# A change to a kernel

A Trainium2 kernel in Tile. Each change is traced through the code before it is run; then its result is given, and at the end why.

## The inputs

From the reference program:

~~~python
D_MODEL = 1024
BATCH = 1
SEQ = 512
DEPTH = 1
GRID_W = 64
N_HEADS = 16
HEAD_DIM = D_MODEL // N_HEADS
ATTN_WIDTH = N_HEADS * HEAD_DIM
WIN_ROWS = 8
WIN_COLS = 16
Q_COLS = 16
K_COLS = 32
N_CBLK = GRID_W // Q_COLS
LRU_WIDTH = D_MODEL
LRU_BLOCKS = 16
LRU_BLOCK = LRU_WIDTH // LRU_BLOCKS
LRU_C = 8.0
CONV_W = 4
CONV_LEFT = 2
D_FF = 2816
FFN_RES = 0.5
EPS = 1e-6
IN_WIDTH = 2 * LRU_WIDTH + 3 * ATTN_WIDTH + 2 * D_MODEL
DEPTH_2 = 2
HEAD_DIM_2 = 64
SC_WIDTH = 512
SC_TAPS = 3
DA_HEADS = 8
DA_WIDTH = DA_HEADS * HEAD_DIM_2
DA_PAIRS = ((128, 1), (512, 4), (2048, 16))
CC_WIDTH = 512
CC_TAPS = 31
SB_HEADS = 8
SB_WIDTH = SB_HEADS * HEAD_DIM_2
BLOCK_Q = 128
FFN_TAPS = 3
REL_BUCKETS = 32
REL_MAX_DIST = 2048
N_EVEN = (DEPTH_2 + 1) // 2
N_ODD = DEPTH_2 // 2
EVEN_IN = 3 * SC_WIDTH + 3 * DA_WIDTH
EVEN_MIX = SC_WIDTH + DA_WIDTH
ODD_IN = 2 * CC_WIDTH + 3 * SB_WIDTH
ODD_MIX = CC_WIDTH + SB_WIDTH
_drawn_inputs = setup_inputs
def setup_inputs(seed=0):
    out = dict(first_inputs(seed))
    for name, value in second_inputs(seed + 1).items():
        if name != "x":
            out[name + "_2"] = value
    return out
def setup_inputs(seed=0):
    import zlib
    import numpy as np
    out = dict(_drawn_inputs(seed))
    spreads = {}
    factors = {'norm_ffn1': 3.245,
     'norm_mix': 3.57,
     'q_norm': 8.0,
     'k_norm': 8.0,
     'rel_pos_bias': 14.614,
     'norm_ffn2': 13.157,
     'b_cc_2': 133.9,
     'ln_cc_b_2': 200.0,
     'b_ffn_conv_2': 123.933,
     'conv_b': 2.892,
     'norm_g_2': 18.804,
     'rel_bias_2': 63.088,
     'ln_cc_g_2': 64.0}
    for name, (base, spread) in spreads.items():
        noise = np.random.default_rng([zlib.crc32(name.encode()), seed]).standard_normal(out[name].shape)
        drawn = base * np.exp(spread * noise) if base else spread * noise
        out[name] = __import__('jax').numpy.asarray(drawn.astype(out[name].dtype))
    for name, factor in factors.items():
        out[name] = (out[name] * factor).astype(out[name].dtype)
    return out
~~~

## The kernel

This version passes the check below. Parts that the changes do not touch are left out, as marked.

~~~python
import math
from contextlib import ExitStack
import numpy as np
import concourse.bass as bass
import concourse.tile as tile
from concourse import mybir
F32 = mybir.dt.float32
F32R = mybir.dt.float32r
AF = mybir.ActivationFunctionType
ALU = mybir.AluOpType
PSUM = bass.MemoryType.PSUM
DRAM = bass.MemoryType.DRAM
P = 128
S = 512
D = 1024
KD = D // P
DFF = 2816
KF = DFF // P
EPS = 1e-6
NEG = -1.0e30
NH = 16
DH = 64
CAUSAL = [(0, n + 1) for n in range(4)]
GELU_C = math.sqrt(2.0 / math.pi)
WARM = 10
HALVES = (slice(0, S // 2), slice(S // 2, S))
WHOLE = slice(0, S)
class Split:
    def __init__(self, raw, lo):
        self.raw, self.lo, self.shape = raw, lo, raw.shape
    def __getitem__(self, i):
        return Split(self.raw[i], self.lo[i])
    def rearrange(self, *a, **kw):
        return Split(self.raw.rearrange(*a, **kw), self.lo.rearrange(*a, **kw))
class Net:
    def __init__(self, ctx, tc, ins):
        self.ctx, self.tc, self.nc, self.ins = ctx, tc, tc.nc, ins
        pool = lambda name, **kw: ctx.enter_context(tc.tile_pool(name=name, **kw))
        self.cp = pool("const", bufs=1)
# ... lines 40 to 56 left out
        self.V = self.cp.tile([P, n], F32, name="vecs")
        nc.sync.dma_start(self.V[:, 0:KD], ins["vecs"][:, 0:KD])
        self.XA = self.xp.tile([P, KD, S], F32, name="x")
        self.X = [self.XA[:, k, :] for k in range(KD)]
        self.ones = self.cp.tile([P, P], F32, name="ones")
        nc.vector.memset(self.ones, 1.0)
        self.epst = self.cp.tile([P, 1], F32, name="epst")
        nc.vector.memset(self.epst, EPS)
        self.ident = self.cp.tile([P, P], F32, name="ident")
# ... lines 66 to 70 left out
    def consts(self):
        self.nc.sync.dma_start(self.V[:, KD:], self.ins["vecs"][:, KD:])
        self.nc.sync.dma_start(self.ident, self.ins["ident"])
        self.spread = self.cp.tile([P, P], F32, name="spread")
        self.nc.vector.tensor_scalar(self.spread, self.ident, -0.5, None, ALU.mult)
    def psum(self, kind="m", bank=None):
        if kind == "o":
            self.turn = 1 - self.turn if bank is None else bank
            return self.ps[kind].tile([P, S], F32, name="pso", tag=f"o{self.turn}", bufs=1)
        return self.ps[kind].tile([P, S], F32, name=f"ps{kind}", tag=kind)
    def vec(self, name, i):
        o, n = VEC_OFF[name]
        return self.V[:, o + i : o + i + 1]
    def tmp(self, name="t", n=S, dt=F32):
        return self.tp.tile([P, n], dt, name=name, tag="t")
    def wload(self, src, alloc=None, cuts=None):
        nc = self.nc
        n = math.prod(src.shape[1:])
        src, second = (src.raw, src.lo) if isinstance(src, Split) else (src, None)
        raw = self.wp.tile([P, 1024], F32, name="raw", tag="raw", bufs=3)
        if cuts is None:
            dst = raw[:, :n]
            if len(src.shape) == 3:
                dst = dst.rearrange("p (m k) -> p m k", m=src.shape[1])
            nc.sync.dma_start(dst, src)
        if alloc is None:
            his = [self.wp.tile([P, 1024], F32R, name="whi", tag="whi", bufs=3)[:, :n]]
            los = [self.wp.tile([P, 1024], F32R, name="wlo", tag="wlo", bufs=3)[:, :n]]
        else:
            his, los = alloc()
        if cuts is not None:
            his, los = ([t[:, a:b] for a, b in zip((0,) + cuts, cuts)] for t in (his[0], los[0]))
        out, c0 = [], 0
        for hi, lo in zip(his, los):
            c = slice(c0, c0 + hi.shape[1])
            if cuts is not None:
                nc.sync.dma_start(raw[:, c], src[:, c])
                self.load_x(HALVES[0], c0 // P, c.stop // P)
            nc.scalar.copy(hi, raw[:, c])
            if second is not None:
                dst = lo
                if len(src.shape) == 3:
                    dst = dst.rearrange("p (m k) -> p m k", m=src.shape[1])
                nc.sync.dma_start(dst.bitcast(F32), second)
            else:
                nc.vector.tensor_tensor(out=lo, in0=raw[:, c], in1=hi.bitcast(F32), op=ALU.subtract)
            out += [(hi[:, f : f + P], lo[:, f : f + P]) for f in range(0, hi.shape[1], P)]
            c0 = c.stop
        return out
    def presplit(self, name):
        nc, src = self.nc, self.ins[name]
        lo = self.dp.tile(list(src.shape), F32, name=name + "_lo")
        self.ins[name] = Split(src, lo)
        for m in range(src.shape[0]):
            raw = self.wp.tile([P, 1024], F32, name="raw", tag="raw", bufs=3)
# ... lines 126 to 133 left out
    def split(self, pool, src, tag, name="sp", bufs=None, eng=None):
        nc = self.nc
        hi = pool.tile([P, S], F32R, name=name + "h", tag=tag, bufs=bufs)
        lo = pool.tile([P, S], F32R, name=name + "l", tag=tag, bufs=bufs)
        nc.scalar.copy(hi, src)
        (eng or nc.vector).tensor_tensor(out=lo, in0=src, in1=hi.bitcast(F32), op=ALU.subtract)
        return hi, lo
    def mm3(self, out, w, x, start, stop):
        nc = self.nc
        nc.tensor.matmul(out, w[0], x[0], start=start, stop=False)
        nc.tensor.matmul(out, w[1], x[0], start=False, stop=False)
        nc.tensor.matmul(out, w[0], x[1], start=False, stop=stop)
    def mmk(self, out, w, acts, ks, c, first, last):
        for k in ks:
            self.mm3(out, w[k - min(ks)], [a[:, c] for a in acts[k]], k == first, k == last)
    def proj(self, src, acts, kind="m", key=None):
        if key in self.ready:
            return self.ready.pop(key)
        ps = self.psum(kind)
        K = len(acts)
        for k0 in range(0, K, 8):
            ks = range(k0, min(K, k0 + 8))
            w = self.wload(src[:, k0 * P : ks.stop * P])
            ks = self.order or ks
            self.mmk(ps, w, acts, ks, WHOLE, ks[0] if self.order else 0, ks[-1] if self.order else K - 1)
        return ps
    def begin(self, tiles, allocs=(), before=lambda c: None, after=lambda: None, first=None):
# ... lines 161 to 178 left out
    def finish(self, src, acts, split, evac, after, pool=None, first=0):
        K = len(acts)
# ... lines 181 to 186 left out
        if pool is not None:
            n1 = (K - first) * P
            alloc = lambda: [[pool.tile([P, n1], F32R, name=nm, tag="w", bufs=2 * split)] for nm in ("oh", "ol")]
# ... lines 190 to 205 left out
    def stat(self, t, c, first, of="x", direct=False):
        nc = self.nc
        if direct:
            sq = self.tp.tile([P, S // 2], F32, name="sq", tag="sq", bufs=2)
            for h in HALVES:
                if c.start <= h.start < c.stop:
                    nc.scalar.activation(sq, t[:, h], AF.Square)
                    self.sums(sq, h, c, of)
            return
        if first and c.start == 0:
            self.acc[of] = self.tp.tile([P, S], F32, name="acc", tag="acc", bufs=1)
        acc = self.acc[of]
        if first:
            nc.scalar.activation(acc[:, c], t[:, c], AF.Square)
        else:
            sq = self.tmp("sq")
            nc.scalar.activation(sq[:, c], t[:, c], AF.Square)
            nc.vector.tensor_tensor(out=acc[:, c], in0=acc[:, c], in1=sq[:, c], op=ALU.add)
    def stat2(self, ts, c):
        nc = self.nc
        sq = [self.tp.tile([P, S // 2], F32, name="sq", tag="sq", bufs=2) for _ in ts]
        for q, t in zip(sq, ts):
            nc.scalar.activation(q, t[:, c], AF.Square)
        nc.vector.tensor_tensor(out=sq[0], in0=sq[0], in1=sq[1], op=ALU.add)
        self.sums(sq[0], c, c, "x")
    def sums(self, sq, h, c, of):
        new = (of, c.start) not in self.st
        if new:
            self.st[of, c.start] = self.psum("t")
        st = self.st[of, c.start]
        for i, b in enumerate(range(h.start // P, h.stop // P)):
            self.nc.tensor.matmul(
                st[:, b : b + 1], sq[:, i * P : (i + 1) * P], self.ones[:, 0:1], start=new and i == 0, stop=True,
                skip_group_check=True)
    def rnorm(self, of, n, R, c):
        nc = self.nc
        if of in self.acc:
            self.sums(self.acc[of][:, c], c, c, of)
            if c.stop == S:
                del self.acc[of]
        st = self.st.pop((of, c.start))
        b0, b1 = c.start // P, c.stop // P
        T = lambda nm: self.tp.tile([P, 4], F32, name=nm, tag="sm", bufs=8)[:, b0:b1]
        v, u, r, y = T("v"), T("u"), T("r"), T("y")
        nc.vector.tensor_scalar(v, st[:, b0:b1], 1.0 / n, EPS, ALU.mult, ALU.add)
        nc.scalar.activation(u, st[:, b0:b1], AF.Sqrt, bias=self.epst, scale=1.0 / n)
        nc.vector.reciprocal(r, u)
        for b in range(b1 - b0):
            i = slice(b, b + 1)
            nc.vector.scalar_tensor_tensor(y[:, i], r[:, i], v[:, i], r[:, i], ALU.mult, ALU.mult)
        nc.vector.scalar_tensor_tensor(r, y, -3.0, r, ALU.add, ALU.mult)
        bc = self.psum("t")
        for b in range(b0, b1):
            nc.tensor.matmul(
                bc[:, b * P : (b + 1) * P], r[:, b - b0 : b - b0 + 1].to_broadcast([P, P]), self.spread,
                start=b == b0, stop=True, skip_group_check=True)
        if R is not None:
            nc.scalar.copy(R[:, c], bc[:, c])
        return bc
    def new_R(self):
        return self.tp.tile([P, S], F32, name="R", tag="R", bufs=2)
    def alloc_h(self):
        self.H = [[self.hp.tile([P, S], F32R, name=n, tag="h") for n in ("hh", "hl")] for _ in range(KD)]
    def h_scaled(self, spec, k, c):
        nc = self.nc
        g = self.vec(spec[1], spec[2] + k)
        hi, lo = self.H[k]
        nc.scalar.activation(hi[:, c], self.X[k][:, c], AF.Copy, scale=g)
        nc.vector.scalar_tensor_tensor(lo[:, c], self.X[k][:, c], g, hi[:, c].bitcast(F32), ALU.mult, ALU.subtract)
    def prep(self, spec, c):
# ... lines 276 to 284 left out
        R = self.rnorm("x", D, None, c)
# ... lines 286 to 294 left out
    def load_x(self, c, k0=0, k1=KD):
        x = self.ins["x"].rearrange("k p s -> p k s")
        for k in range(k0, k1, 4):
            ks = slice(k, min(k1, k + 4))
            self.nc.sync.dma_start(self.XA[:, ks, c], x[:, ks, c])
    def first_prep(self, spec):
        for c in HALVES:
            self.load_x(c)
        self.alloc_h()
        for k in range(KD):
            self.h_scaled(spec, k, WHOLE)
        for k in range(KD):
            self.stat(self.X[k], WHOLE, k == 0)
    def updated(self, nxt, m, c, last=False):
        if nxt[0] == "end":
            return self.nc.sync.dma_start(self.out[m][:, c], self.X[m][:, c])
        if nxt[0] == "scaled":
            if m == 0 and c.start == 0:
                self.alloc_h()
            self.h_scaled(nxt, m, c)
        self.stat(self.X[m], c, m == 0, "x", last)
    def post(self, mix, gname, g0, nxt, c):
        nc = self.nc
        R = self.rnorm("mix", D, None, c)
# ... lines 319 to 335 left out
    def first_begin(self, tiles, allocs):
        spec = PREP["f1"]
        def before(c):
            if c.start:
                self.load_x(c)
                scaled(c)
        def scaled(c):
            for k in range(KD):
                self.h_scaled(spec, k, c)
        def after():
            self.consts()
            for k in range(KD):
                self.stat(self.X[k], WHOLE, k == 0)
            self.prep(spec, WHOLE)
        self.alloc_h()
        self.begin(tiles, allocs, before, after, lambda: scaled(HALVES[0]))
    def ffn(self, up, down, nxt, conv=None, post=None, extra=None):
        nc, tc = self.nc, self.tc
        with tc.tile_pool(name="mida", bufs=KD) as sa, tc.tile_pool(name="mid", bufs=2 * KF - KD) as sp:
            with tc.tile_pool(name="ft", bufs=2) as fp:
                part = lambda nm: [sp.tile([P, S], F32R, name=nm, tag="s") for _ in range(2)]
# ... lines 357 to 363 left out
                R = self.R
                if conv is not None:
                    pads = [fp.tile([P, S + 2], F32, name=f"pad{i}", bufs=1) for i in range(2)]
# ... lines 367 to 370 left out
                for j in range(KF):
                    pg = self.proj(up[2 * j], h, "m", key=(up.tensor.name, 2 * j))
                    pu = self.proj(up[2 * j + 1], h, "o", key=(up.tensor.name, 2 * j + 1))
                    gp = fp.tile([P, S], F32, name="gp", tag="gp")
# ... lines 375 to 385 left out
                    md = fp.tile([P, S], F32, name="md", tag="md")
# ... lines 387 to 392 left out
            with tc.tile_pool(name="fm", bufs=KD) as mp:
                mix = {}
                def evac(m, ps, c, last=False):
                    if post is None:
                        t = self.tmp("dx")
                        nc.vector.scalar_tensor_tensor(t[:, c], ps, 0.5, R[:, c], ALU.mult, ALU.mult)
                        nc.vector.tensor_tensor(out=self.X[m][:, c], in0=self.X[m][:, c], in1=t[:, c], op=ALU.add)
                        self.updated(nxt, m, c, last)
                    else:
                        if m not in mix:
                            mix[m] = mp.tile([P, S], F32, name="mix", tag="mix")
                        nc.vector.tensor_tensor(out=mix[m][:, c], in0=ps, in1=R[:, c], op=ALU.mult)
                        self.stat(mix[m], c, m == 0, "mix", last)
                def after(c):
                    if post is not None:
                        self.post(mix, *post, nxt, c)
                    self.prep(nxt, c)
                self.finish(down, mids, 3 if nxt[0] == "normed" else 2, evac, after)
    def attention(self, ap, Q, K, V, blocks, step, logits, out, mask=None, lag=1, bank=None):
        nc = self.nc
        W, todo = [], [(a, b) for a in range(2) for b in range(4)]
        ps = {}
        for t in range(len(todo) + lag + 1):
# ... lines 416 to 426 left out
            if lag <= t < len(todo) + lag:
# ... lines 428 to 430 left out
                if b == 0:
                    W.append([ap.tile([P, 3 * step + 4, P], F32R, name=f"p{i}", tag=f"p{i}", bufs=2) for i in "hl"])
# ... lines 433 to 438 left out
                nc.scalar.copy(ph, src)
                nc.vector.tensor_tensor(out=pl, in0=src, in1=ph.bitcast(F32), op=ALU.subtract)
            if t in (4 + lag, 8 + lag):
                a = int(t > 4 + lag)
# ... lines 443 to 454 left out
                out(a, o[0:DH], o[DH:P])
            yield
    def values(self, ap, v):
        nc = self.nc
        vt = self.psum("t")
        for b in range(4):
            c = slice(b * P, (b + 1) * P)
            nc.tensor.transpose(vt[:, c], v[:, c], self.ident)
        src = vt.rearrange("p (g a d) -> p g a d", a=2, d=DH)
        V = ap.tile([P, 4, 2, 2, DH], F32R, name="v", tag="v", bufs=2)
        nc.scalar.copy(V[:, :, :, 0], src)
        nc.vector.tensor_tensor(out=V[:, :, :, 1], in0=src, in1=V[:, :, :, 0].bitcast(F32), op=ALU.subtract)
        return V
    @staticmethod
    def some(gen, n):
        for _ in range(n):
            if next(gen, StopIteration) is StopIteration:
                return
            yield
    @staticmethod
    def chain(*gens):
        for g in gens:
            if g is not None:
                yield from g
    @staticmethod
    def weave(*gens):
        live = [[g, n, 0] for g, n in gens if g is not None and n]
        while any(i < n for _, n, i in live):
            e = min((e for e in live if e[2] < e[1]), key=lambda e: (e[2] + 0.5) / e[1])
            next(e[0], None)
            e[2] += 1
        for g, _, _ in live:
            for _ in g:
                pass
    def softmax(self, ap, bias):
        nc = self.nc
        def f(a, b, ps, n):
            l = ap.tile([P, n], F32, name="l", tag="l", bufs=2)
            m = ap.tile([P, 1], F32, name="m", tag="m", bufs=8)
            bb = bias(a, b)
            nc.vector.tensor_tensor_reduce(l, ps[:, :n], bb, -1.0, 3.0e38, ALU.add, ALU.min, m)
            den = ap.tile([P, 1], F32, name="den", tag="m", bufs=8)
            nc.scalar.activation(l, l, AF.Exp, bias=m, scale=-1.0, accum_out=den)
            rd = ap.tile([P, 1], F32, name="rd", tag="m", bufs=8)
            nc.vector.reciprocal(rd, den)
            nc.vector.tensor_scalar(l, l, rd, None, ALU.mult)
            return l
        return f
    def stack_q(self, ap, q, bufs):
        nc = self.nc
        Q = []
        for a in range(2):
            z, y = slice(a * DH, (a + 1) * DH), slice((1 - a) * DH, (2 - a) * DH)
            t = ap.tile([P, S], F32R, name="qs", tag="q", bufs=bufs)
            nc.scalar.activation(t[z], q[z], AF.Copy, scale=0.125)
            nc.vector.scalar_tensor_tensor(t[y], q[z], 0.125, t[z].bitcast(F32), ALU.mult, ALU.subtract)
            Q.append(t)
        return Q
    def stack_k(self, ap, k, bufs, copy):
        nc = self.nc
        K = []
        for a in range(2):
            z, y = slice(a * DH, (a + 1) * DH), slice((1 - a) * DH, (2 - a) * DH)
            kh = ap.tile([P, S], F32R, name="kh", tag="k", bufs=bufs)
            kl = ap.tile([P, S], F32R, name="kl", tag="k", bufs=bufs)
            nc.scalar.copy(kh[z], k[z])
            nc.vector.tensor_tensor(out=kl[z], in0=k[z], in1=kh[z].bitcast(F32), op=ALU.subtract)
            nc.scalar.copy(kh[y], kh[z])
            copy(kl[y], kl[z])
            K.append((kh, kl))
        return K
    def softplus_neg(self, pool, lam, n):
        nc = self.nc
        T = lambda nm: pool.tile([P, n], F32, name=nm)
# ... lines 529 to 547 left out
    def lru_conv(self, lp, pad, ps, m):
        nc = self.nc
        nc.scalar.copy(pad[:, 2 : S + 2], ps)
        xc = lp.tile([P, S], F32, name="xc", tag="xc", bufs=1)
        w = lambda t: self.vec("conv_w", t * KD + m)
        nc.scalar.activation(xc, pad[:, 0:S], AF.Identity, bias=self.vec("conv_b", m), scale=w(0))
        for t in range(1, 4):
            nc.vector.scalar_tensor_tensor(xc, pad[:, t : t + S], w(t), xc, ALU.mult, ALU.add)
        return xc, self.split(lp, xc, "xs", "xs", 2)
    def lru_gates(self, lp, d, m, xc, xs, gw, p2, m4, hb, th):
        nc = self.nc
        pr = []
        for g in range(2):
            ps = self.psum("m")
            self.mm3(ps, gw[2 * d + g], xs, True, True)
            t = th if g == 0 else lp.tile([P, S], F32, name="wx", tag="wx", bufs=2)
            bi = (2 * d + g) * KD + m
            nc.scalar.activation(t, ps, AF.Tanh, bias=hb[:, bi : bi + 1], scale=0.5)
            pr.append(t)
        i = d * KD + m
        wx = pr[1]
        e1 = lp.tile([P, S], F32, name="e1", tag="e1", bufs=1)
# ... lines 570 to 572 left out
        nq = lp.tile([P, S], F32, name="nq", tag="nq", bufs=2)
# ... lines 574 to 579 left out
    def lru_scan(self, yp, st):
        nc = self.nc
        for th, a, wx in st:
            nc.vector.scalar_tensor_tensor(wx, wx, -0.25, th, ALU.mult, ALU.mult)
        (_, a0, w0), (_, a1, w1) = st
        hs = yp.tile([P, S], F32, name="hs", tag="hs", bufs=KD)
        nc.vector.tensor_tensor_scan(w0, a0, w0, 0.0, ALU.mult, ALU.add)
        nc.vector.tensor_tensor_scan(w1[:, ::-1], a1[:, ::-1], w1[:, ::-1], 0.0, ALU.mult, ALU.add)
        nc.vector.tensor_tensor(out=hs, in0=w0, in1=w1, op=ALU.add)
        return hs
    def gelu_times(self, hs, ps):
        nc = self.nc
        gr = self.tmp("gr")
        nc.scalar.copy(gr, ps)
        t = self.tmp("g2")
        nc.scalar.activation(t, gr, AF.Square)
        nc.vector.tensor_scalar(t, t, 0.044715, 1.0, ALU.mult, ALU.add)
        nc.vector.tensor_tensor(out=t, in0=t, in1=gr, op=ALU.mult)
        nc.scalar.activation(t, t, AF.Tanh, scale=GELU_C)
        nc.vector.scalar_tensor_tensor(t, t, 1.0, gr, ALU.add, ALU.mult)
        nc.vector.tensor_tensor(out=hs, in0=t, in1=hs, op=ALU.mult)
    def sigm2(self, ps):
        s = self.tmp("sg")
        self.nc.scalar.activation(s, ps, AF.Tanh, scale=0.5)
        return s
    def mixer1(self, nxt):
        nc, tc, ins = self.nc, self.tc, self.ins
        w_in = ins["w_in"]
        with ExitStack() as ctx:
            pool = lambda name, bufs: ctx.enter_context(tc.tile_pool(name=name, bufs=bufs))
            c1, yp = pool("m1c", 1), pool("m1y", KD)
            inner = ctx.enter_context(ExitStack())
            lp, ap = (inner.enter_context(tc.tile_pool(name=n, bufs=2)) for n in ("m1l", "m1a"))
            h = self.H
# ... lines 614 to 616 left out
            part = lambda i: [flat(ap.tile([P, 10, P], F32R, name="b" + i, tag="p" + i, bufs=2))]
            self.begin(
                [(("q", 0), w_in[2 * KD]), (("k", 0), w_in[3 * KD]), (("xr", 0), w_in[0]), (("v", 0), w_in[6 * KD])],
                [lambda: (part("h"), part("l"))])
            lo, ln = VEC_OFF["lam"]
            p2, m4 = self.softplus_neg(c1, self.V[:, lo : lo + ln], ln)
            bo, bn = VEC_OFF["b_gates"]
            hb = c1.tile([P, bn], F32, name="hb")
            nc.vector.tensor_scalar(hb, self.V[:, bo : bo + bn], 0.5, None, ALU.mult)
            heads = c1.tile([P, 2], F32, name="heads")
            nc.sync.dma_start(heads, ins["heads"])
            t = self.wp.tile([P, 1024], F32, name="raw", tag="raw", bufs=3)
            nc.sync.dma_start(t[0:48], ins["sel"])
            sel = c1.tile([48, 1024], F32R, name="sel")
            nc.scalar.copy(sel, t[0:48])
            sp = c1.tile([48, P], F32R, name="ssp")
            nc.vector.memset(t[0:48, 0:P], 0.0)
            nc.scalar.copy(sp, t[0:48, 0:P])
            pad = c1.tile([P, S + 3], F32, name="xp")
            nc.gpsimd.memset(pad[:, 0:2], 0.0)
            nc.gpsimd.memset(pad[:, S + 2 : S + 3], 0.0)
            NR = 16
            roots = c1.tile([P, 2 * S + NR], F32, name="roots")
# ... lines 640 to 643 left out
            HS, YA, QK, VV = {}, {}, {}, {}
            def unit(m):
                if m < KD:
                    raws, sqs = [], []
                    def sums(w):
                        for b in range(4):
                            o = 8 * w + 2 * b
                            nc.tensor.matmul(
                                st[:, o : o + 2], sqs[w][:, b * P : (b + 1) * P], heads, start=o == 0, stop=True,
                                skip_group_check=True)
                    for w in range(2):
                        ps = self.proj(w_in[(2 + w) * KD + m], h, key=("qk"[w], m))
                        raw = ap.tile([P, S], F32, name="qr", tag="qr", bufs=3)
                        nc.scalar.copy(line(raw), grid(ps))
                        sq = self.tmp("sq")
                        nc.scalar.activation(sq, raw, AF.Square)
                        raws.append(raw)
                        sqs.append(sq)
                        if w == 0:
                            yield
                            st = self.psum("t")
                        else:
                            sums(0)
                            yield
                    ps = self.proj(w_in[m], h, key=("xr", m))
                    sums(1)
                    nc.vector.tensor_scalar(ss, st[:, 0:NR], 1.0 / DH, EPS, ALU.mult, ALU.add)
                    xc, xs = self.lru_conv(lp, pad, ps, m)
                    gw = self.wload(ins["lru_w"][m])
                    yield
                    ps = self.proj(w_in[6 * KD + m], h, key=("v", m))
                    v = ap.tile([P, S], F32, name="v", tag="qr", bufs=3)
                    nc.scalar.copy(line(v), grid(ps))
                    yield
                    sts = [self.lru_gates(lp, d, m, xc, xs, gw, p2, m4, hb, ths[d]) for d in range(2)]
                    VV[m] = self.values(ap, v)
                    if m == 0:
                        self.ready["ga"] = self.proj(w_in[4 * KD], h, "o")
                    nc.scalar.activation(roots, roots, AF.Sqrt)
                    rs = c1.tile([P, NR], F32, name="rs", tag="rs", bufs=2)
# ... lines 684 to 687 left out
                    nc.vector.tensor_tensor(
                        out=sp[32 : 32 + NR], in0=rt[0:NR, 0:P], in1=sp[0:NR].bitcast(F32), op=ALU.subtract)
                    HS[m] = self.lru_scan(yp, sts)
                    yield
                if 0 <= m - 1 < KD:
                    self.gelu_times(HS[m - 1], self.proj(w_in[KD + m - 1], h, key="gr"))
                    yield
                    s = self.sigm2(self.proj(w_in[4 * KD + m - 1], h, key="ga"))
                    nc.vector.scalar_tensor_tensor(HS[m - 1], s, 1.0, HS[m - 1], ALU.add, ALU.mult)
                    yield
                if m >= 2:
                    merge(m - 2, self.sigm2(self.proj(w_in[5 * KD + m - 2], h)))
                    yield
                if m < KD:
                    for w in range(2):
# ... lines 703 to 711 left out
            def attend(m):
                bts = []
                for a in range(2):
                    bt = ap.tile([P, 896], F32, name="bt", tag="bt", bufs=2)
                    nc.sync.dma_start(bt, ins["rpb"][2 * m + a])
                    bts.append(bt)
                def bias(a, n):
                    return bts[a][:, off[n] : off[n] + P * (rng[n][1] - rng[n][0])]
                ya = yp.tile([P, S], F32, name="ya", tag="ya", bufs=2)
                YA[m] = ya
                def put(a, o, p):
                    z = slice(a * DH, (a + 1) * DH)
                    nc.scalar.copy(grid(ya)[z], line(o))
                    nc.vector.tensor_tensor(out=grid(ya)[z], in0=line(p), in1=grid(ya)[z], op=ALU.add)
                return self.attention(ap, *QK.pop(m), VV.pop(m), rng, 2, self.softmax(ap, bias), put)
            def merge(i, s):
                nc.vector.scalar_tensor_tensor(YA[i], s, 1.0, YA[i], ALU.add, ALU.mult)
                nc.vector.scalar_tensor_tensor(HS[i], HS[i], 0.5, YA[i], ALU.mult, ALU.add)
            for m in range(KD + 1):
                n = 4 * (m < KD) + 2 * (m > 0) + (m > 1)
                self.weave((unit(m), n), (attend(m - 1) if m > 0 else None, 10))
            merge(KD - 1, self.sigm2(self.proj(w_in[6 * KD - 1], h)))
            inner.close()
            op = pool("m1o", 2 * KD)
            Y = [self.split(op, HS[m], "y", "y") for m in range(KD)]
            def evac(m, ps, c, last=False):
                nc.vector.scalar_tensor_tensor(self.X[m][:, c], ps, 0.5, self.X[m][:, c], ALU.mult, ALU.add)
                self.updated(nxt, m, c, last)
            self.finish(ins["w_out"], Y, 0, evac, lambda c: self.prep(nxt, c))
    def even(self, nxt):
        nc, tc, ins = self.nc, self.tc, self.ins
        with ExitStack() as ctx:
            pool = lambda name, bufs: ctx.enter_context(tc.tile_pool(name=name, bufs=bufs))
            yp, early = pool("ey", 8), pool("eye", 8)
            inner = ctx.enter_context(ExitStack())
            bp, c1, ap, lp = (inner.enter_context(tc.tile_pool(name=n, bufs=1)) for n in ("eb", "ec", "ea", "el"))
            NB = 640
            scr = self.dp.tile([8, NB], F32, name="scr")
            ta, tb = (ap.tile([P, 1024], F32, name="vb", tag="v", bufs=2) for _ in range(2))
# ... lines 751 to 761 left out
            part = lambda i: [flat(bp.tile([P, 13, P], F32R, name="b" + i, tag="p" + i, bufs=2))]
            self.begin(
                [(("q", 0), w_in[12]), (("k", 0), w_in[16]), (("v", 0), w_in[20]), (("c", 0), w_in[4]), (("x", 0), w_in[8])],
                [lambda: (part("h"), part("l"))] * 2)
            pads = [c1.tile([P, S + 2], F32, name=f"pe{i}") for i in range(2)]
            for t in pads:
                nc.gpsimd.memset(t[:, 0:2], 0.0)
            Y, QK, VV = {}, {}, {}
            def unit(m):
                q = self.stack_q(ap, self.proj(w_in[12 + m], h, key=("q", m)), 4)
                yield
                QK[m] = q, self.stack_k(ap, self.proj(w_in[16 + m], h, key=("k", m)), 8, nc.scalar.copy)
                yield
                ps = self.proj(w_in[20 + m], h, key=("v", m))
                v = self.tmp("v")
                nc.scalar.copy(v, ps)
                VV[m] = self.values(ap, v)
                yield
            def gated(ms):
                for m in ms:
                    pc = self.proj(w_in[4 + m], h, key=("c", m))
                    gc = lp.tile([P, S], F32, name="gc", tag="gc", bufs=1)
                    nc.scalar.copy(gc, pc)
                    yield
                    px = self.proj(w_in[8 + m], h, key=("x", m))
                    pad = pads[m % 2]
                    nc.vector.tensor_tensor(out=pad[:, 2:], in0=px, in1=gc, op=ALU.mult)
                    t = yp.tile([P, S], F32, name="cv", tag="y")
                    w = lambda i: self.vec("w_sc", i * 4 + m)
                    nc.scalar.activation(t, pad[:, 2:], AF.Copy, scale=w(2))
                    nc.vector.scalar_tensor_tensor(t, pad[:, 1 : S + 1], w(1), t, ALU.mult, ALU.add)
                    nc.vector.scalar_tensor_tensor(t, pad[:, 0:S], w(0), t, ALU.mult, ALU.add)
                    yield
                    pb = self.proj(w_in[m], h)
                    nc.vector.tensor_tensor(out=t, in0=pb, in1=t, op=ALU.mult)
                    Y[m] = t
                    yield
            def attend(m):
                bts = []
                for a in range(2):
                    bt = ap.tile([P, S], F32, name="bt", tag="bt", bufs=2)
                    base = scr[2 * m + a : 2 * m + a + 1, :]
                    nc.sync.dma_start(bt, bass.AP(tensor=base.tensor, offset=base.offset, ap=[[1, P], [1, S]]))
                    bts.append(bt)
                yb = yp.tile([P, S], F32, name="yb", tag="y")
                Y[4 + m] = yb
                def put(a, o, p):
                    z = slice(a * DH, (a + 1) * DH)
                    nc.scalar.copy(yb[z], o)
                    nc.vector.tensor_tensor(out=yb[z], in0=p, in1=yb[z], op=ALU.add)
                bias = lambda a, n: bts[a][:, 0 : P * (n + 1)][:, ::-1]
                return self.attention(bp, *QK.pop(m), VV.pop(m), CAUSAL, 3, self.softmax(ap, bias), put)
            extra = gated(range(4))
            YS = {}
            for m in range(5):
                if m > 1:
                    for k in list(Y):
                        if len(YS) < 4 and k not in YS and k < 4 + m - 1:
                            YS[k] = self.split(early, Y[k], "y", "y", eng=nc.vector)
                take = (2, 2, 2, 2, 4)[m]
                steps = self.chain(unit(m) if m < 4 else None, self.some(extra, take))
                self.weave((steps, 3 * (m < 4) + take), (attend(m - 1) if m > 0 else None, 10))
            inner.close()
            op = pool("eo", 2 * KD - 8)
            YS.update({k: self.split(op, Y[k], "y", "y") for k in range(KD) if k not in YS})
            self.order = list(YS)
            self.out_proj(yp, ins["w_out_even"], YS, 4, KD, nxt, pool("ew", 1))
            self.order = None
    def out_proj(self, yp, w, Y, split, g0, nxt, wpool, part=None, k0=0):
        nc = self.nc
        mix = {}
        def evac(m, ps, c, last=False):
            if m not in mix:
                mix[m] = yp.tile([P, S], F32, name="mix", tag="y")
            if part is None:
                nc.scalar.copy(mix[m][:, c], ps)
            else:
                nc.vector.tensor_tensor(out=mix[m][:, c], in0=ps, in1=part[m][:, c], op=ALU.add)
            self.stat(mix[m], c, m == 0, "mix", last)
        def after(c):
            self.post(mix, "norm_g", g0, nxt, c)
            self.prep(nxt, c)
        self.finish(w, Y, split, evac, after, wpool, k0)
    def odd(self, nxt):
        nc, tc, ins = self.nc, self.tc, self.ins
        with ExitStack() as ctx:
            pool = lambda name, bufs: ctx.enter_context(tc.tile_pool(name=name, bufs=bufs))
            yp, cp, kp = pool("oy", 8), pool("oyc", KD), pool("ok", 1)
            inner = ctx.enter_context(ExitStack())
            bp, c1, ap = (inner.enter_context(tc.tile_pool(name=n, bufs=1)) for n in ("ob", "oc", "oa"))
            h, w_in, w_out = self.H, ins["w_in_odd"], ins["w_out_odd"]
            flat = lambda t: t.rearrange("p k q -> p (k q)")[:, :1024]
            part = lambda i: [flat(bp.tile([P, 13, P], F32R, name="b" + i, tag="p" + i, bufs=2))]
            self.begin(
                [(("gate", 0), w_in[4]), (("a", 0), w_in[0]), (("q", 0), w_in[8]), (("k", 0), w_in[12]), (("v", 0), w_in[16])],
                [lambda: (part("h"), part("l"))] * 2)
            T = 31
            cm = self.tmp("cm")
            nc.sync.dma_start(cm[:, 0:P], ins["cmask"])
            mask = [c1.tile([P, P], F32R, name=f"mask{i}") for i in range(2)]
            for t, u in zip(mask, (self.ident, cm[:, 0:P])):
                nc.scalar.copy(t, u)
            zero = c1.tile([P, 1], F32, name="zero")
            nc.gpsimd.memset(zero, 0.0)
            pads = [c1.tile([P, S + T - 1], F32, name=f"po{i}") for i in range(2)]
            for t in pads:
                nc.gpsimd.memset(t[:, 0 : T - 1], 0.0)
            def stick(a, n, ps, w):
                f = ap.tile([P, S + 1], F32, name="f", tag="f", bufs=3)
                s = ps[:, :w]
                nc.gpsimd.memset(f[:, w : w + 1], 1.0)
                nc.scalar.activation(f[:, :w], s, AF.Sigmoid, scale=-1.0)
                nc.scalar.activation(s, s, AF.Sigmoid)
                r = f[:, :w][:, ::-1]
                nc.vector.tensor_tensor_scan(r, r, zero.to_broadcast([P, w]), 1.0, ALU.mult, ALU.add)
                nc.vector.tensor_tensor(out=f[:, :w], in0=s, in1=f[:, 1 : w + 1], op=ALU.mult)
                return f
            C, YD, QK, VV = {}, {}, {}, {}
            def unit(m):
                qk = self.stack_q(kp, self.proj(w_in[8 + m], h, key=("q", m)), 4)
                yield
                QK[m] = qk, self.stack_k(kp, self.proj(w_in[12 + m], h, key=("k", m)), 8, nc.scalar.copy)
                yield
                ps = self.proj(w_in[16 + m], h, key=("v", m))
                v = self.tmp("v")
                nc.scalar.copy(v, ps)
                VV[m] = self.values(ap, v)
                yield
            def gated(m):
                pg = self.proj(w_in[4 + m], h, key=("gate", m))
                C[m] = yp.tile([P, S], F32, name="cv", tag="y")
                nc.scalar.activation(C[m], pg, AF.Sigmoid)
                yield
                pa = self.proj(w_in[m], h, key=("a", m))
                nc.vector.tensor_tensor(out=pads[m % 2][:, T - 1 :], in0=pa, in1=C[m], op=ALU.mult)
                yield
            NT = 3
            def conv(m):
                t, pad = self.psum("o", 1), pads[m % 2]
                w = lambda i: self.vec("w_cc", i * 4 + m)
                nc.scalar.activation(C[m], pad[:, T - 1 :], AF.Identity, bias=self.vec("b_cc", m), scale=w(T - 1))
                for step in range(6):
                    for i in range(T - 1):
                        if i * 6 // (T - 1) != step:
                            continue
                        if (i + 1) * NT // (T - 1) > i * NT // (T - 1):
                            u = ap.tile([P, S], F32, name="tap", tag="tap", bufs=1)
                            nc.scalar.activation(u, pad[:, i : i + S], AF.Copy, scale=w(i))
                            nc.gpsimd.tensor_tensor(out=C[m], in0=C[m], in1=u, op=ALU.add)
                        elif i == 0:
                            nc.vector.tensor_scalar(t, pad[:, 0:S], w(0), None, ALU.mult)
                        else:
                            nc.vector.scalar_tensor_tensor(t, pad[:, i : i + S], w(i), t, ALU.mult, ALU.add)
                    if step == 5:
                        nc.vector.tensor_tensor(out=C[m], in0=t, in1=C[m], op=ALU.add)
                    yield
            def norm():
                yield
                yield
                mu = self.psum("t")
                for m in range(4):
                    nc.tensor.matmul(mu, self.ones, C[m], start=m == 0, stop=m == 3)
                yield
                mus = self.tmp("mus")
                nc.scalar.activation(mus, mu, AF.Copy, scale=1.0 / 512)
                for m in range(4):
                    nc.gpsimd.tensor_tensor(out=C[m], in0=C[m], in1=mus, op=ALU.subtract)
                    self.stat(C[m], WHOLE, m == 0, "ln")
                    yield
            def scaled():
                R = self.rnorm("ln", 512, None, WHOLE)
                for m in range(4):
                    nc.vector.scalar_tensor_tensor(C[m], C[m], self.vec("ln_g", m), R, ALU.mult, ALU.mult)
                    nc.scalar.activation(C[m], C[m], AF.Silu, bias=self.vec("ln_b", m))
                    YC.append(self.split(kp if m < 2 else op, C[m], "q" if m < 2 else "y", "y", 4))
            def outs():
                for k in range(3):
                    YS.append(self.split(cp, YD[k], "y", "y"))
                    yield
                for m in range(0, KD, 2):
                    w = self.wload(w_out[m : m + 2, :, : 3 * P].rearrange("m p k -> p m k"))
                    for i in range(2):
                        ps = self.psum("m")
                        self.mmk(ps, w[3 * i :], YS, range(3), WHOLE, 0, 2)
                        PART.append(kp.tile([P, S], F32, name="part", tag="k", bufs=8))
                        nc.scalar.copy(PART[-1], ps)
                        yield
            YC, YS, PART = [], [], []
            def attend(m):
                yb = yp.tile([P, S], F32, name="yd", tag="y")
                YD[m] = yb
                def put(a, o, p):
                    z = slice(a * DH, (a + 1) * DH)
                    u = self.tmp("yp")
                    nc.scalar.copy(u[z], p)
                    nc.scalar.copy(yb[z], o)
                    nc.gpsimd.tensor_tensor(out=yb[z], in0=yb[z], in1=u[z], op=ALU.add)
                return self.attention(bp, *QK.pop(m), VV.pop(m), CAUSAL, 3, stick, put, mask, 2, 0)
            for g in (gated(0), unit(0)):
                for _ in g:
                    pass
            convs = self.chain(*(conv(m) for m in range(4)))
            self.weave((self.chain(gated(1), unit(1)), 5), (attend(0), 11), (self.some(convs, 8), 8))
            self.weave((self.chain(gated(2), unit(2), gated(3)), 7), (attend(1), 11), (self.some(convs, 8), 8))
            self.weave((unit(3), 3), (attend(2), 11), (convs, 8))
            self.weave((attend(3), 11), (norm(), 8), (outs(), 11))
            inner.close()
            op, wpool = pool("oo", 1), pool("ow", 1)
            YS.append(self.split(cp, YD[3], "y", "y"))
            N = 3
            w = [self.wload(w_out[m][:, 3 * P :]) for m in range(N)]
            ps = [self.psum(kind) for kind in "mmo"]
            for m in range(N):
                self.mmk(ps[m], w[m], YS, range(3, 4), WHOLE, 3, None)
            scaled()
            acts = YS + YC
            for m in range(N):
                self.mmk(ps[m], w[m][1:], acts, range(4, KD), WHOLE, None, KD - 1)
                self.ready["out", m] = ps[m]
            self.out_proj(yp, w_out, acts, KD - N, 5 * KD, nxt, wpool, PART, 3)
STAGES = ("f1", "m1", "f2", "e", "f3", "o", "f4")
PREP = {
    "f1": ("scaled", "norm_ffn1", 0),
    "m1": ("normed", "norm_mix", 0),
    "f2": ("scaled", "norm_ffn2", 0),
    "e": ("normed", "norm_g", 0),
    "f3": ("scaled", "norm_g", 2 * KD),
    "o": ("normed", "norm_g", 4 * KD),
    "f4": ("scaled", "norm_g", 6 * KD),
}
def build(tc, ins, out, stages=STAGES):
    with ExitStack() as ctx:
        n = Net(ctx, tc, ins)
        n.out = out
        n.early = stages[0] != "f1"
# ... lines 997 to 1020 left out
VEC_OFF = {}
def _cols(v):
    v = np.asarray(v, np.float32)
    return v.reshape(-1, P).T
def _mk(w):
    w = np.asarray(w)
    K, M = w.shape[0] // P, w.shape[1] // P
    return np.ascontiguousarray(w.reshape(K, P, M, P).transpose(2, 1, 0, 3).reshape(M, P, K * P))
def _mk2(w):
    a = _mk(w)
    n = a.shape[0] // 2
    return np.ascontiguousarray(np.stack([a[:n], a[n:]], 1).reshape(a.shape))
def _bucket_tables():
    d = np.arange(640) - 127
    dd = np.maximum(d, 1).astype(np.float32)
    large = 16 + (np.log(dd / np.float32(16)) / np.float32(math.log(128)) * np.float32(16)).astype(np.int32)
    b = np.where(d < 16, d, np.minimum(large, 31))
    b = np.maximum(b, 0)
    onehot = (b[None, :] == np.arange(32)[:, None]).astype(np.float32)
    cnt = (d <= 128).astype(int) + (d % 4 == 0) + (d % 16 == 0)
    cnt = np.where(d >= 0, cnt, 0)
    lnc = np.where(cnt > 0, np.log(np.maximum(cnt, 1)), NEG).astype(np.float32)
    return onehot, np.ascontiguousarray(np.broadcast_to(lnc, (8, 640)))
def _rpb(r):
    r = np.asarray(r)
    full = np.full((16, 15, 96), NEG, np.float32)
    full[:, :, 33:64] = r
    inner = np.full((16, 15, 96), NEG, np.float32)
    inner[:, :, 40:56] = r[:, :, 7:23]
    out = np.empty((16, 8, 16, 896), np.float32)
    for i in range(16):
        a = 48 - 16 - i
        mid = inner[:, :, a : a + 48]
        own = np.full((16, 15, 16), NEG, np.float32)
        own[:] = full[:, :, 48 - i : 64 - i]
# ... lines 1056 to 1070 left out
def layout(x, norm_ffn1, w_ffn1_gu, w_ffn1_down, norm_mix, w_in, conv_w, conv_b, lru_w_gates, lru_b_gates,
# ... lines 1072 to 1074 left out
    A = np.asarray
# ... lines 1076 to 1078 left out
    tile2 = lambda v: np.tile(A(v).reshape(-1), 2)[:, None]
# ... lines 1080 to 1122 left out
def kernel(**inputs):
# ... lines 1124 to 1127 left out
    ins = {
        n: nc.dram_tensor(n, v.shape, mybir.dt.from_np(v.dtype), kind="ExternalInput").ap() for n, v in arrays.items()
    }
    out = nc.dram_tensor("out_0", (KD, P, S), F32, kind="ExternalOutput").ap()
# ... lines 1132 to 1136 left out
~~~

## The check

Each version is built for the chip and then run in the instruction-level simulator with its race detector on. The run must end, and the outputs must be finite and agree with the reference within bounds. A version can fail by a data race, a semaphore race, a deadlock, NaN or inf, wrong values, a read of memory that it has not written, or a refusal by the build. The simulator fills memory that was never written with NaN and refuses most reads of bytes that still belong to an earlier tile. Tile gives a tile its slot at its first write; tiles of one tag take their slots in the order in which the code first writes them, while other ready work may be reordered; a deadlock over slots is found when the kernel is built.

## Change 1, to the kernel above

~~~diff
--- before.py
+++ after.py
@@ -832,7 +832,7 @@
         mix = {}
         def evac(m, ps, c, last=False):
             if m not in mix:
-                mix[m] = yp.tile([P, S], F32, name="mix", tag="y")
+                mix[m] = part[m] if part else yp.tile([P, S], F32, name="mix", tag="y")
             if part is None:
                 nc.scalar.copy(mix[m][:, c], ps)
             else:
@@ -846,9 +846,11 @@
         nc, tc, ins = self.nc, self.tc, self.ins
         with ExitStack() as ctx:
             pool = lambda name, bufs: ctx.enter_context(tc.tile_pool(name=name, bufs=bufs))
-            yp, cp, kp = pool("oy", 8), pool("oyc", KD), pool("ok", 1)
+            yp, cp, kp = pool("oy", 8), pool("oyc", KD + 1), pool("ok", 1)
             inner = ctx.enter_context(ExitStack())
             bp, c1, ap = (inner.enter_context(tc.tile_pool(name=n, bufs=1)) for n in ("ob", "oc", "oa"))
+            taps = inner.enter_context(ExitStack())
+            vp = taps.enter_context(tc.tile_pool(name="ov", bufs=1))
             h, w_in, w_out = self.H, ins["w_in_odd"], ins["w_out_odd"]
             flat = lambda t: t.rearrange("p k q -> p (k q)")[:, :1024]
             part = lambda i: [flat(bp.tile([P, 13, P], F32R, name="b" + i, tag="p" + i, bufs=2))]
@@ -863,7 +865,7 @@
                 nc.scalar.copy(t, u)
             zero = c1.tile([P, 1], F32, name="zero")
             nc.gpsimd.memset(zero, 0.0)
-            pads = [c1.tile([P, S + T - 1], F32, name=f"po{i}") for i in range(2)]
+            pads = [vp.tile([P, S + T - 1], F32, name=f"po{i}") for i in range(2)]
             for t in pads:
                 nc.gpsimd.memset(t[:, 0 : T - 1], 0.0)
             def stick(a, n, ps, w):
@@ -905,7 +907,7 @@
                         if i * 6 // (T - 1) != step:
                             continue
                         if (i + 1) * NT // (T - 1) > i * NT // (T - 1):
-                            u = ap.tile([P, S], F32, name="tap", tag="tap", bufs=1)
+                            u = vp.tile([P, S], F32, name="tap", tag="tap", bufs=1)
                             nc.scalar.activation(u, pad[:, i : i + S], AF.Copy, scale=w(i))
                             nc.gpsimd.tensor_tensor(out=C[m], in0=C[m], in1=u, op=ALU.add)
                         elif i == 0:
@@ -928,12 +930,19 @@
                     nc.gpsimd.tensor_tensor(out=C[m], in0=C[m], in1=mus, op=ALU.subtract)
                     self.stat(C[m], WHOLE, m == 0, "ln")
                     yield
-            def scaled():
                 R = self.rnorm("ln", 512, None, WHOLE)
                 for m in range(4):
                     nc.vector.scalar_tensor_tensor(C[m], C[m], self.vec("ln_g", m), R, ALU.mult, ALU.mult)
+                for m in range(4):
                     nc.scalar.activation(C[m], C[m], AF.Silu, bias=self.vec("ln_b", m))
-                    YC.append(self.split(kp if m < 2 else op, C[m], "q" if m < 2 else "y", "y", 4))
+                yield
+                for m in range(4):
+                    hi = kp.tile([P, S], F32R, name="yh", tag="q", bufs=4)
+                    lo = (lp if m < 3 else cp).tile([P, S], F32R, name="yl", tag="y")
+                    nc.scalar.copy(hi, C[m])
+                    nc.vector.tensor_tensor(out=lo, in0=C[m], in1=hi.bitcast(F32), op=ALU.subtract)
+                    YC.append((hi, lo))
+                    yield
             def outs():
                 for k in range(3):
                     YS.append(self.split(cp, YD[k], "y", "y"))
@@ -964,16 +973,17 @@
             self.weave((self.chain(gated(1), unit(1)), 5), (attend(0), 11), (self.some(convs, 8), 8))
             self.weave((self.chain(gated(2), unit(2), gated(3)), 7), (attend(1), 11), (self.some(convs, 8), 8))
             self.weave((unit(3), 3), (attend(2), 11), (convs, 8))
-            self.weave((attend(3), 11), (norm(), 8), (outs(), 11))
+            taps.close()
+            lp = ctx.enter_context(tc.tile_pool(name="ol", bufs=3, side="right"))
+            self.weave((attend(3), 11), (norm(), 13), (outs(), 11))
             inner.close()
-            op, wpool = pool("oo", 1), pool("ow", 1)
+            wpool = pool("ow", 1)
             YS.append(self.split(cp, YD[3], "y", "y"))
             N = 3
             w = [self.wload(w_out[m][:, 3 * P :]) for m in range(N)]
             ps = [self.psum(kind) for kind in "mmo"]
             for m in range(N):
                 self.mmk(ps[m], w[m], YS, range(3, 4), WHOLE, 3, None)
-            scaled()
             acts = YS + YC
             for m in range(N):
                 self.mmk(ps[m], w[m][1:], acts, range(4, KD), WHOLE, None, KD - 1)
~~~

### Trace

**Step 1. The hunks in order.**
- `out_proj`: `mix[m]` becomes `part[m]` when `part` is non-empty. It touches `kp` tag "k" instead of `yp` tag "y".
- `odd` pools: `cp` goes from 8 to 9 slots. A nested stack `taps` holds the new pool `vp`.
- `pads` moves from `c1` to `vp`, and `tap` moves from `ap` to `vp`.
- `scaled()` is dissolved into `norm()`. The rnorm, scaling, Silu and four splits are now woven with attention. High parts go to `kp` tag "q"; low parts go to a new pool `lp` (three) and `cp` (one).
- Before the last weave, `taps.close()` runs and `lp` opens with `side="right"`. The norm count goes from 8 to 13, and pool "oo" is gone.

**Step 2. Is `part[m]` valid for every m, and is adding in place safe?** In `odd`, `outs` runs `range(0, KD, 2)` with two appends each, so PART has 8 entries, m = 0..7, each a full `[P, S]` copy of a three-block partial product. `mix[m][:, c]` and `part[m][:, c]` are now the same bytes. The add is `out=mix, in0=ps, in1=part`, with identical access patterns for output and second input and PSUM as the only other tensor. It has one PSUM input and is fp32. Element i is read before element i is written, and `tensor_tensor` has no two-port mode that would split one tensor in halves (the Trainium skill's account of the Vector modes gives it only 1x and 2x_1P). Would a second evacuation of the same half add twice? `evac` receives a distinct `c` for the split last columns; the calling loop in `finish` is left out, but a repeated call would also have repeated the squares in `stat`. In `even`, `part` is None, so the old tile is made.

**Step 3. Lifetime of PART.** `kp` is in `ctx`, like `yp`, so it outlives `out_proj`. Tag "k" has 8 slots; four units write 16 tiles, then PART writes 8, and nothing follows. The mix tiles can stay live through `post`. The body of `post` is left out, but it receives the same shape and dtype as before.

**Step 4. Tag "q" of `kp`, four slots.** `stack_q` writes two tiles per unit, eight in all. Before the last weave, units 2 and 3 hold the four slots. `yh` 0 and 1 take the tiles of unit 2, whose readers are in `attend(2)`, already emitted. `yh` 2 and 3 need the tiles of unit 3, read by `attend(3)`. Could they be emitted ahead of those reads and close a cycle?
Weave keys are (i+0.5)/n. Attention has 8+2+1 = 11 trips, with keys 0.045 (t=0), 0.500 (t=5), 0.591 (t=6), 0.682 (t=7) and 0.955 (t=10). Norm trips are 0 and 1 empty; 2 mu; 3 to 6 stats; 7 rnorm through Silu (0.577); 8 split 0 (0.654); 9 split 1 (0.731); 10 split 2 (0.808); 11 split 3 (0.885); and 12 the end. `todo` has 8 entries, and the logits of entry t belong to t = 0..7, though those lines are left out. Splits 2 and 3 come after t=7. Nothing a Q reader needs depends on `yh`, so the slot wait goes backwards only.

**Step 5. The norm count.** The yields are 2 + 1 + 4 + 1 + 4 = 12, and the thirteenth `next` has default None. YC is complete after the weave. `acts = YS + YC` is 4 + 4 in the old order, since YD[3] is appended to YS before the concatenation.

**Step 6. `cp` and `lp` slots.** `cp` gets three splits (6 tiles), one `yl` for m=3, and the split of YD[3] (2 tiles): 9 tiles for 9 slots. `lp` gets m = 0, 1, 2 in 3 slots. Neither tag reuses a slot, so neither can block. Each `yl` is written whole before the late `mmk` reads it.

**Step 7. `vp` closed early.** Conv trips are 4 × 6 = 24, spent as 8 + 8 + 8. The third weave drains `convs`, and `gated(3)` ended in the second. No pad or tap access is emitted after `taps.close()`. `vp` was the last left-side pool opened in `odd`, so the close is in stack order. New tiles over those bytes wait for old accessors through Tile's tracked releases, as when `inner` closes and "ow" opens.

**Step 8. `lp` opened on `ctx` while `inner` is open.** `inner.close()` later removes `ap`, `c1` and `bp` beneath it in time. On one stack that would be out of order; `side="right"` places it at the other end. No printed line outside the diff uses this argument, and `__init__` is partly left out, so acceptance of the argument is an unseen point. The names resolve: `norm` runs first inside the weave, after `lp` is assigned, and `conv` runs after `vp` exists.

**Step 9. Space.** The first phase grows by one 2 KiB tile in `cp`. In KiB: yp 16, cp 18, kp 24, bp 26, masks 1, pads 4.2, f 6, v 8, tap 2, about 105. In `mixer1` over the same base, the printed tiles give: c1 about 11, hs and ya 20, lp 16, p 20, qr 6, v 8, bt 7, some 88, plus q, k, l and others partly left out. Whether it exceeds `odd` cannot be told from the printed lines. In the last weave, 6 KiB of `lp` replaces about 6.3 of `vp`. Afterwards yp 16 + cp 18 + kp 24 + lp 6 equals the old 16 + 16 + 24 + 8. The limit itself cannot be formed, since `__init__` is partly left out; no overflow is shown.

**Step 10. rnorm inside the weave.** It needs `self.acc["ln"]`, complete after trip 6 with all four squares, and trip 7 follows. No other `stat` is open: `outs` and `attend` call none. `sums` takes one "t" PSUM tile, with `start` at b=0 only. v and u read it, then `bc` takes another. `bc` needs r, so the first is already releasable. Could `bc`, held over four scalings, block attention? Those scalings need only C, `vec` and `bc`, never an attention result, so they can proceed. Attention's own PSUM tags are left out, but `mu` already lived among them. `bc` has its own tile, and two live tiles never share a bank.

**Step 11. Values.** C[m] has its mean removed before `stat`. It is scaled by `ln_g` and R, then passes through Silu with bias, then splits with `hi` from ScalarE and `lo = C - hi`. This is the arithmetic of `split`. Separating the loops changes only issue order; each Silu still follows its own multiply through the same tile. The deleted call site loses no wait, since the data dependencies are tracked.

**Step 12. The `o` bank.** `attend(3)` uses bank 0 and leaves `turn` at 0, so `psum("o")` still gives bank 1, freed by conv's final add. It stays in use until `out_proj` evacuates it.

**Step 13. Weighing.** No certain fault was found. The riskiest new access is `yh` taking the Q slots of unit 3 during `attend(3)`. It is closed by the 13-trip count, which puts split 2 at 0.808, after the last logits at 0.682. Smaller risks are a build refusal over the right-side pool or the extra 2 KiB, and a slot cycle in unseen PSUM use. The forecast is a pass.

Verdict before the run: it passes the check (chance of passing: 80 in 100).

### Result

The version passed the check. It also gave the right result on a Trainium2 chip.

## Why change 1 passed

A near version deadlocked:

~~~text
DeadlockException: Deadlock detected!
Tile mix_18233 (needed by I-18234, InstTensorTensor from kernel.py::839) is waiting for a slot of tag 'y' of pool 'oy' (bufs=8); all of that tag's slots are held by cv_16515, cv_16595, cv_16987, cv_17331, mix_18152, mix_18156, mix_18161, mix_18212.
Tile raw_18998 (needed by I-18999, InstDMACopy from kernel.py::95) is waiting for a slot of tag 'raw' (without tag= or offset=, a tile's tag is its name) of pool 'wts' (bufs=3); all of that tag's slots are held by raw_18633, raw_18643, raw_18653.
[cut]
~~~

From that version to this one (the hunks that bear on the fault; 2 others are left out):

~~~diff
--- before.py
+++ after.py
@@ -833,5 +833,5 @@
         def evac(m, ps, c, last=False):
             if m not in mix:
-                mix[m] = yp.tile([P, S], F32, name="mix", tag="y")
+                mix[m] = part[m] if part else yp.tile([P, S], F32, name="mix", tag="y")
             if part is None:
                 nc.scalar.copy(mix[m][:, c], ps)
@@ -847,7 +847,9 @@
         with ExitStack() as ctx:
             pool = lambda name, bufs: ctx.enter_context(tc.tile_pool(name=name, bufs=bufs))
-            yp, cp, kp = pool("oy", 8), pool("oyc", KD), pool("ok", 1)
+            yp, cp, kp = pool("oy", 8), pool("oyc", KD + 1), pool("ok", 1)
             inner = ctx.enter_context(ExitStack())
             bp, c1, ap = (inner.enter_context(tc.tile_pool(name=n, bufs=1)) for n in ("ob", "oc", "oa"))
+            taps = inner.enter_context(ExitStack())
+            vp = taps.enter_context(tc.tile_pool(name="ov", bufs=1))
             h, w_in, w_out = self.H, ins["w_in_odd"], ins["w_out_odd"]
             flat = lambda t: t.rearrange("p k q -> p (k q)")[:, :1024]
@@ -937,5 +939,5 @@
                 for m in range(4):
                     hi = kp.tile([P, S], F32R, name="yh", tag="q", bufs=4)
-                    lo = C[m].bitcast(F32R)
+                    lo = (lp if m < 3 else cp).tile([P, S], F32R, name="yl", tag="y")
                     nc.scalar.copy(hi, C[m])
                     nc.vector.tensor_tensor(out=lo, in0=C[m], in1=hi.bitcast(F32), op=ALU.subtract)
@@ -972,4 +974,6 @@
             self.weave((self.chain(gated(2), unit(2), gated(3)), 7), (attend(1), 11), (self.some(convs, 8), 8))
             self.weave((unit(3), 3), (attend(2), 11), (convs, 8))
+            taps.close()
+            lp = ctx.enter_context(tc.tile_pool(name="ol", bufs=3, side="right"))
             self.weave((attend(3), 11), (norm(), 13), (outs(), 11))
             inner.close()
~~~

The tight place is tag 'y' of pool 'oy', `bufs=8`. `out_proj` makes eight `mix` entries, m = 0..7, and `post` takes the whole `mix` dictionary, so they are likely all live together. In the near version `lo = C[m].bitcast(F32R)` made each `cv` tile the low half of an activation, so four `cv` slots stayed held until the last output projection had read them. Only four were left for `mix`. The message shows exactly that: cv_16515, cv_16595, cv_16987, cv_17331 and four `mix` tiles hold all eight, and mix_18233, the fifth, waits. The cycle is likely closed because the `cv` tiles are released only by later matmuls; the wait for raw_18998 is likely the weight loads stuck behind it.

The passing version removes both sides. `mix[m] = part[m] if part else yp.tile(...)` asks 'oy' for no `mix` slot in `odd`, since PART already holds eight tiles in tag "k" of `kp`, and adding in place has identical patterns. `(lp if m < 3 else cp).tile(...)` gives the low parts three new slots plus the ninth of `cp`, so `cv` is free after its split. Either edit alone is not run. The slot rule comes from the message and the code.

The trace in hindsight. The forecast was right. Steps 2, 3 and 6 decided it: PART has eight tiles, tag "k" is written by nothing later, and `cp` needs 6 + 1 + 2 = 9 slots. The trace recounted the new tags but never added `cv` and `mix` tiles in tag 'y' of 'oy', the count on which the near version deadlocked; step 13 ranked `yh` as riskiest instead. The result settles step 8's doubt about `side="right"`, step 9's unformed space limit and step 10's unseen PSUM use in attention. Steps 2, 4, 8, 9, 10 and 12 rested partly on left-out lines of `finish`, `attention` or `__init__`.

To carry over. When a change makes an operand share a tile instead of copying it, or moves results to another tag, add up every tile of that tag still live at the last allocation, including those whose final reader comes after it.
